# A change to a kernel

A Trainium2 kernel in raw Bass. Each change is traced through the code before it is run; then its result is given, and at the end why.

## The inputs

From the reference program:

~~~python
D_MODEL = 2048
BATCH = 1
SEQ = 512
DEPTH = 2
DEC_BATCH = 8
DEC_SEQ = 4
PAST_LEN = 2048
PAGE_SIZE = 128
N_A_LAYERS = DEPTH // 2
N_B_LAYERS = DEPTH - N_A_LAYERS
CONV_WIDTH = 3
CONV_DIM = D_MODEL
N_HEADS = 8
HEAD_DIM = D_MODEL // (2 * N_HEADS)
V_DIM = 2 * HEAD_DIM
QK_DIM = N_HEADS * 2 * HEAD_DIM
ATTN_DIM = N_HEADS * V_DIM
ROT_DIM = HEAD_DIM // 4
ROPE_THETA = 500000.0
Q_BLOCK = 128
EPS = 1e-6
LAMBDA_INITS = tuple(0.8 - 0.6 * math.exp(-0.3 * (N_A_LAYERS + j)) for j in range(N_B_LAYERS))
kernel_name = 'yoco_shortconv_diffattn_step'
_drawn_inputs = setup_inputs
def setup_inputs(seed: int = 0) -> dict:
    key = jax.random.key(seed)
    ks = jax.random.split(key, 20)
    f32 = jnp.float32
    n_pages = PAST_LEN // PAGE_SIZE
    n_used = DEC_BATCH * n_pages
    n_phys = n_used + max(1, n_used // 4)
    def nrm(k, shape, scale):
        return jax.random.normal(k, shape, f32) * scale
    def gain(k, shape):
        return 1.0 + 0.02 * jax.random.normal(k, shape, f32)
    page_table = jax.random.permutation(ks[0], n_phys)[:n_used].reshape(DEC_BATCH, n_pages).astype(jnp.int32)
    return {
        'x_prompt': nrm(ks[1], (BATCH, SEQ, D_MODEL), 1.0),
        'x_sample': nrm(ks[2], (DEC_BATCH, DEC_SEQ, D_MODEL), 1.0),
        'state_conv': nrm(ks[3], (N_A_LAYERS, DEC_BATCH, CONV_WIDTH - 1, CONV_DIM), 1.0),
        'cache_k': nrm(ks[4], (n_phys, PAGE_SIZE, N_HEADS, 2, HEAD_DIM), 1.0),
        'cache_v': nrm(ks[5], (n_phys, PAGE_SIZE, N_HEADS, V_DIM), 1.0),
        'page_table': page_table,
        'norm_a': gain(ks[6], (N_A_LAYERS, D_MODEL)),
        'w_in_a': nrm(ks[7], (N_A_LAYERS, D_MODEL, 4 * CONV_DIM), D_MODEL ** -0.5),
        'conv_w': nrm(ks[8], (N_A_LAYERS, CONV_WIDTH, CONV_DIM), CONV_WIDTH ** -0.5),
        'w_out_a': nrm(ks[9], (N_A_LAYERS, CONV_DIM, D_MODEL), CONV_DIM ** -0.5),
        'norm_kv': gain(ks[10], (D_MODEL,)),
        'w_kv': nrm(ks[11], (D_MODEL, QK_DIM + ATTN_DIM), D_MODEL ** -0.5),
        'k_norm': gain(ks[12], (HEAD_DIM,)),
        'norm_b': gain(ks[13], (N_B_LAYERS, D_MODEL)),
        'w_in_b': nrm(ks[14], (N_B_LAYERS, D_MODEL, QK_DIM + ATTN_DIM), D_MODEL ** -0.5),
        'q_norm': gain(ks[15], (N_B_LAYERS, HEAD_DIM)),
        'lam': nrm(ks[16], (N_B_LAYERS, 4, HEAD_DIM), 0.1),
        'subln_w': gain(ks[17], (N_B_LAYERS, V_DIM)),
        'w_out_b': nrm(ks[18], (N_B_LAYERS, ATTN_DIM, D_MODEL), ATTN_DIM ** -0.5),
    }
def setup_inputs(seed=0):
    import zlib
    import numpy as np
    out = dict(_drawn_inputs(seed))
    spreads = {}
    factors = {'norm_kv': 2.833, 'k_norm': 3.044, 'norm_b': 5.992, 'q_norm': 8.0, 'subln_w': 8.0}
    for name, (base, spread) in spreads.items():
        noise = np.random.default_rng([zlib.crc32(name.encode()), seed]).standard_normal(out[name].shape)
        drawn = base * np.exp(spread * noise) if base else spread * noise
        out[name] = __import__('jax').numpy.asarray(drawn.astype(out[name].dtype))
    for name, factor in factors.items():
        out[name] = (out[name] * factor).astype(out[name].dtype)
    return out
~~~

## The kernel

This version passes the check below. Parts that the changes do not touch are left out, as marked.

~~~python
import math
from contextlib import ExitStack
import concourse.bass as bass
from concourse import mybir
F32 = mybir.dt.float32
F32R = mybir.dt.float32r
I32 = mybir.dt.int32
ALU = mybir.AluOpType
ACT = mybir.ActivationFunctionType
AX = mybir.AxisListType
ds = bass.ds
P = 128
D = 2048
KT = D // P
SEQ = 512
NSEQ, NEW = 8, 4
CONV = 3
H = 8
HC = 2 * H
# ... lines 20 to 22 left out
NPG = 16
PAST = NPG * PAGE
G = 2
GP = SEQ // G
GS = NSEQ * NEW // G
# ... lines 28 to 30 left out
ROT = HD // 4
# ... lines 32 to 41 left out
class Chain:
    def __init__(self, eng, sem, base=0):
        self.eng, self.sem, self.base, self.n = eng, sem, base, 0
    def link(self, ins):
        ins.then_inc(self.sem, 1)
        self.n += 1
        self.eng.wait_ge(self.sem, self.base + self.n)
# ... lines 49 to 57 left out
def project_hi(pe, m, s, out, xh, xl):
    for k in range(KT):
        for x in (xh, xl):
            for g in range(G):
                pe.matmul(out[:, g, 0:GT], m.WH[s][:, k * P:(k + 1) * P], x[:, k * T + g * GT:k * T + (g + 1) * GT],
                          start=(k == 0 and x is xh), stop=False, skip_group_check=True)
def project_lo(pe, m, s, out, xh):
    for k in range(KT):
        for g in range(G):
            last = pe.matmul(out[:, g, 0:GT], m.WL[s][:, k * P:(k + 1) * P], xh[:, k * T + g * GT:k * T + (g + 1) * GT],
                             start=False, stop=(k == KT - 1), skip_group_check=True)
    return last
def rsqrt(act, step, at, total, n, m, out, out_squared=None):
    act.activation(out, total, ACT.Ln, bias=m.EPSC[0:total.shape[0], 0:1], scale=1.0 / n).then_inc(step, 1)
    act.wait_ge(step, at + 1)
    if out_squared is not None:
        act.activation(out_squared, out, ACT.Exp, scale=-1.0).then_inc(step, 1)
    return act.activation(out, out, ACT.Exp, scale=-0.5).then_inc(step, 1)
def weight_memory(nc, m, ctx, name):
    m.WH = [ctx.enter_context(nc.sbuf_tensor(f"{name}_hi{s}", [P, D], F32R)) for s in range(SLOTS)]
    m.WL = [ctx.enter_context(nc.sbuf_tensor(f"{name}_lo{s}", [P, D], F32R)) for s in range(SLOTS)]
def memory(nc, ctx):
    def sb(name, shape, dt=F32):
        return ctx.enter_context(nc.sbuf_tensor(name, shape, dt))
# ... lines 82 to 89 left out
    m.PS = ctx.enter_context(nc.psum_tensor("psum", [P, 8, 512], F32))
    return m
def read_inputs(nc, m, d, st):
    with ExitStack() as ctx:
        def sb(name, shape, dt=F32):
            return ctx.enter_context(nc.sbuf_tensor(name, shape, dt))
        def sem(name):
            return new_sem(nc, m, name)
        xp = sb("xp_rows", [P, TT, D])
        xs = sb("xs_rows", [GS, G, D])
        srow = sb("state_rows", [GS, D])
# ... lines 101 to 114 left out
        def _(sp):
# ... lines 116 to 128 left out
            for at, src, n in rows:
                sp.dma_start(prow[at:at + n, :], src).then_inc(par_in, 16)
# ... lines 131 to 144 left out
        def _(act):
            for k in range(KT):
# ... lines 147 to 149 left out
                act.activation(grouped(m.XH[:, k * T:(k + 1) * T]), xt, ACT.Copy).then_inc(xh_ready, 1)
# ... lines 151 to 156 left out
            rsqrt(act, act_step, 0, m.PS[:, 6:8, 0:GT], D, m, grouped(m.RS[:, :]), grouped(st.RS2[:, :]))
# ... lines 158 to 202 left out
def conv_in(nc, m, d, st):
    cols = [D, 2 * D, 3 * D, 0]
    NB = 4 * KT
    with ExitStack() as ctx:
        def sb(name, shape, dt=F32):
            return ctx.enter_context(nc.sbuf_tensor(name, shape, dt))
        def sem(name):
            return new_sem(nc, m, name)
        raw = [sb(f"a_raw{s}", [P, D]) for s in range(SLOTS)]
# ... lines 212 to 215 left out
        us = sb("u_sample", [P, NSEQ, CONV - 1 + NEW])
# ... lines 217 to 242 left out
        def _(act):
            def split_hi(j, p):
                act.wait_ge(scaled, j * 4 + (p + 1))
                act.wait_ge(block_done, j * 4 + (p + 1))
                act.activation(m.WH[p % 2][:, :], raw[p % 2][:, :], ACT.Copy).then_inc(hi_ready, 1)
            def body(j, last=False):
# ... lines 249 to 254 left out
                act.activation(lastr[:, :], m.PS[0:18, 6, 0:P], ACT.Copy).then_inc(lr_ready, 1)
# ... lines 256 to 263 left out
                act.activation(st.YH[:, ds(j * T, T)], zs[:, :], ACT.Copy).then_inc(yh_ready, 1)
# ... lines 265 to 271 left out
        def _(dve):
# ... lines 273 to 283 left out
            def body(j, last=False):
# ... lines 285 to 294 left out
                for g in range(G):
                    ins = dve.tensor_tensor(us[:, 4 * g:4 * g + 4, 2:6],
                                            psum[1][:, g, GP:GT].rearrange("p (b t) -> p b t", t=NEW),
                                            cg[:, g * GT + GP:(g + 1) * GT].rearrange("p (b t) -> p b t", t=NEW), ALU.mult)
                    if g == 0:
                        chain.link(ins)
                    else:
                        ins.then_inc(evacuated, 1)
# ... lines 303 to 313 left out
                for g in range(G):
                    cvs = cg[:, g * GT + GP:(g + 1) * GT].rearrange("p (b t) -> p b t", t=NEW)
# ... lines 316 to 356 left out
def conv_out(nc, m, d, st):
    with ExitStack() as ctx:
        def sb(name, shape, dt=F32):
            return ctx.enter_context(nc.sbuf_tensor(name, shape, dt))
        def sem(name):
            return new_sem(nc, m, name)
        raw = [sb(f"o_raw{s}", [P, D]) for s in range(SLOTS)]
# ... lines 364 to 391 left out
        def _(act):
            def split_hi(j, s):
                act.wait_ge(raw_in[s % 2], j * 8 + 16 * (s // 2 + 1))
                act.wait_ge(block_done, j + (s + 1))
                act.activation(m.WH[s % 2][:, :], raw[s % 2][:, :], ACT.Copy).then_inc(hi_ready, 1)
            def body(j, last=False):
                for s in range(2):
# ... lines 399 to 401 left out
                    act.activation(m.XH[:, ds((j + s) * T, T)], x1[s][:, :], ACT.Copy).then_inc(xh_ready, 1)
# ... lines 403 to 414 left out
            rsqrt(act, act_step, 0, m.PS[:, 6:8, 0:GT], D, m, grouped(m.RS[:, :]))
# ... lines 416 to 464 left out
def project_heads(nc, m, d, st, kind):
    w, col0, gain = {"q": (d["w_in_b"][0], 0, GB), "k": (d["w_kv"], 0, GKV), "v": (d["w_kv"], D, GKV), "z": (d["w_in_b"][0], D, GB)}[kind]
# ... lines 467 to 470 left out
    with ExitStack() as ctx:
        def sb(name, shape, dt=F32):
            return ctx.enter_context(nc.sbuf_tensor(f"{kind}_{name}", shape, dt))
        def sem(name):
            return new_sem(nc, m, f"{kind}_{name}")
        raw = [sb(f"raw{s}", [P, D]) for s in range(2)]
# ... lines 477 to 514 left out
        def _(act):
# ... lines 516 to 519 left out
            def split_hi(n, s):
                act.wait_ge(scaled, n + 1)
                act.wait_ge(block_done, n + 1)
                act.activation(m.WH[s][:, :], raw[s][:, :], ACT.Copy).then_inc(hi_ready, 1)
            def store_tile(n, s):
                if scratch is not None:
# ... lines 526 to 528 left out
            def store_rows(n, s, slot_uses):
                if turn:
                    act.wait_ge(turned, n + 3)
                    act.wait_ge(rows_out[s], slot_uses * 32 + 32)
                    act.activation(rows[s][:, :], m.PS[:, 6, :], ACT.Copy).then_inc(rows_ready, 1)
                    act.activation(srows[s][:, :], m.PS[0:GS, 7, 0:G * P], ACT.Copy).then_inc(rows_ready, 1)
# ... lines 535 to 549 left out
            def body(n, s):
# ... lines 551 to 554 left out
                if not isinstance(n, int) or n >= 2:
                    store_tile(n - 2, s)
                    half = (pair_of(n, s) - 1)
                    store_rows(n - 2, s, half)
# ... lines 559 to 581 left out
            for s in range(2):
                act.wait_ge(scratch_out[s], 16 * (N // 2 + 1) if scratch is not None else 16)
                act.wait_ge(rows_out[s], 32 * (N // 2 + 1) if turn else 32)
        @block.vector
        def _(dve):
# ... lines 587 to 591 left out
            def finish(n, s, uses):
# ... lines 593 to 607 left out
                half = ROT // 2
                dve.sem_inc(granted, 1)
                chain.link(dve.stream_shuffle(swap[:, :], t32, [(i + half) % ROT for i in range(ROT)]))
# ... lines 611 to 682 left out
def attention(nc, m, d, st):
    NV = NPG + 1
    keys = [("k", p) for p in range(NPG)]
    values = [("v", p) for p in range(NV)]
    items = keys + values
    NR = st.NR
    last_in = {t % NR: it for t, it in enumerate(items)}
    HQ = HC * NEW
    WQ = H * NEW
    B = 32
    NB = P // B
# ... lines 694 to 716 stand in the diff
        prn = sb("probs_new", [NEW, HQ])
        wtn = sb("weights_new", [NEW, WQ])
        mx, mc, mdiag, mb = sb("max_part", [P, HQ]), sb("max_col", [HQ, 1]), sb("max_diag", [HQ, HQ]), sb("max_row", [P, HQ])
        den, inv = sb("denom", [P, HQ]), sb("inv_denom", [P, HQ])
        mask_new, mask_diag = sb("mask_new", [NEW, NEW]), sb("mask_diag", [P, P])
        pages = sb("page_ids", [1, NSEQ * NPG], I32)
        qh, kh, vh = sb("q_head", [P, 2 * SEQ]), sb("k_head", [P, 2 * SEQ]), sb("v_head", [P, TT * VD])
        zh = sb("z_head", [P, 2 * SEQ])
        pp = sb("prompt_probs", [P, 2 * SEQ])
# ... lines 726 to 728 left out
        ro = sb("o_rms", [P, SEQ])
        orow = sb("o_rows", [WQ, D])
        ost = sb("o_sample", [P, HC * G * GS])
        page_in = [sem(f"page_in{s}") for s in range(NR)]
# ... lines 733 to 739 stand in the diff
            sem("shifted"), sem("exp_ready"), sem("den_ready"), sem("den_sum"), sem("wt_ready"), sem("whi_ready"),
            sem("weights_ready"))
        v_hi, v_lo_pool, v_lo_dve, v_used = sem("v_hi"), sem("v_lo_pool"), sem("v_lo_dve"), sem("v_used")
        olo_ready, orow_ready, o_turned, out_taken = sem("olo_ready"), sem("orow_ready"), sem("o_turned"), sem("out_taken")
        head_in = [sem(f"head_in{n}") for n in range(4)]
        prompt_scored, prompt_maxed, prompt_exp, prompt_w = (sem("prompt_scored"), sem("prompt_maxed"), sem("prompt_exp"),
                                                             sem("prompt_w"))
        prompt_turned, prompt_wt, o_done, o_taken = sem("prompt_turned"), sem("prompt_wt"), sem("o_done"), sem("o_taken")
# ... lines 748 to 751 left out
        block = ctx.enter_context(nc.Block())
        KEYS = [0, 1]
        SMALL = 1
# ... lines 755 to 761 stand in the diff
            first = in_slot(range(NPG), t + NR * len(items))
            eng.wait_ge(page_in[t % NR], r * (16 * len(range(t % NR, len(items), NR))) + 16 * (first + t // NR + 1))
        def key_arrived(eng, i, p):
            if isinstance(i, int):
                eng.wait_ge(page_in[p % NR], 16 * (p // NR + 1))
            else:
                arrived(eng, i - 1, p)
        def value_arrived(eng, r, p):
            t = NPG + p
            if isinstance(r, int):
                before = in_slot(range(NPG), t + NR * len(items)) + (NSEQ - 1) * len(range(t % NR, len(items), NR))
                eng.wait_ge(page_in[t % NR], 16 * (before + in_slot(range(NPG, len(items)), t)))
# ... lines 774 to 791 stand in the diff
            n_phys = d["cache_k"].shape[0]
            cache_k = d["cache_k"].rearrange("n p h c d -> n p (h c d)")
            cache_v = d["cache_v"].rearrange("n p h e -> n p (h e)")
            def load(what, seq, p, s):
                if p < NPG:
                    page = sp.value_load(pages[0:1, ds(seq * NPG + p, 1)], min_val=0, max_val=n_phys - 1)
                    src = (cache_k if what == "k" else cache_v)[ds(page, 1), :, :].rearrange("o p n -> (o p) n")
                    dst = ring[s][:, :]
                else:
                    src = new_v[ds(seq, 1), :, :].rearrange("o t n -> (o t) n")
                    dst = ring[s][0:NEW, :]
                sp.sem_inc(granted, 1)
                sp.dma_start(dst, src).then_inc(page_in[s], 16)
            sp.dma_start(pages[:, :], d["page_table"].rearrange("(o b) p -> o (b p)", o=1)).then_inc(ids_in, 16)
# ... lines 806 to 822 stand in the diff
            for t, (_, p) in enumerate(items):
                if t >= NPG:
                    if t - NR >= NPG:
                        split_done(sp, NSEQ - 1, p - NR)
                    else:
                        split_done(sp, NSEQ - 2, last_in[t % NR][1])
                    load("v", NSEQ - 1, p, t % NR)
        @block.gpsimd
        def _(pool):
            def take_cur(i):
                for dst, src in ((qcur, st.QS), (kcur, st.KS)):
                    pool.tensor_copy(dst[:, :].rearrange("p (m t) -> p m t", t=NEW),
                                     src[:, :].rearrange("p (m t) -> p m t", t=G * GS)[:, :, ds(i * NEW, NEW)]).then_inc(cur_ready, 1)
            pool.sem_inc(v_lo_pool, len(POOL_LO))
            pool.memset(mask_new[:, :], 0.0).then_inc(const_step, 1)
            pool.memset(mask_diag[:, :], 0.0).then_inc(const_step, 1)
            pool.memset(qblk[:, :], 0.0).then_inc(const_step, 1)
            take_cur(0)
            pool.wait_ge(const_step, 3)
            pool.affine_select(out=mask_new[:, :], in_=mask_new[:, :], compare_op=ALU.is_ge, fill=BIG, base=0,
                               pattern=[[1, NEW]], channel_multiplier=-1).then_inc(const_ready, 1)
            pool.affine_select(out=mask_diag[:, :], in_=mask_diag[:, :], compare_op=ALU.is_ge, fill=BIG, base=0,
                               pattern=[[-1, P]], channel_multiplier=1).then_inc(const_ready, 1)
            with pool.Fori(0, NSEQ - 1) as r:
                pool.wait_ge(new_scored, r + 1)
                take_cur(r + 1)
                for p in POOL_LO:
                    take_lo(pool, r, p, v_lo_pool)
            for p in POOL_LO:
                take_lo(pool, NSEQ - 1, p, v_lo_pool)
        @block.scalar
        def _(act):
            def load_head(r):
                act.wait_ge(o_done, r + 1)
                for n, (dst, src) in enumerate(((qh, d["q_scratch"]), (kh, d["k_scratch"]), (zh, d["z_scratch"]))):
                    if n == 2:
                        act.wait_ge(y_ready, r + 1)
                    act.dma_start(dst[:, :].rearrange("p (c t) -> p c t", c=2),
                                  src.rearrange("m p t -> p m t")[:, ds(r * 2, 2), :]).then_inc(head_in[n], 16)
                act.dma_start(vh[:, :].rearrange("p (t e) -> p t e", t=TT),
                              d["new_v_prompt"].rearrange("o (t p) h e -> p (o t) (h e)", p=P)[:, :, ds(r * VD, VD)]
                              ).then_inc(head_in[3], 16)
            def weights_hi(r):
                act.wait_ge(wt_ready, r + 1)
# ... lines 867 to 893 stand in the diff
                n = (qb + 1) * P
                act.wait_ge(prompt_maxed, r * TT + (qb + 1))
                for c in range(2):
                    act.activation(pp[:, c * SEQ:c * SEQ + n], m.PS[:, PSC + c, 0:n], ACT.Exp, scale=SCALE,
                                   bias=pmx[:, c:c + 1], accum_out=pden[:, c:c + 1]).then_inc(prompt_exp, 1)
            def prompt_weights(r, qb):
                act.wait_ge(prompt_turned, r * TT + (qb + 1))
# ... lines 901 to 914 stand in the diff
                rsqrt(act, o_ln, r * 2, m.PS[:, SMALL, 0:SEQ], VD, m, ro[:, :])
                act.wait_ge(v_used, r * NV + 2 * NV)
                act.activation(orow[:, :].rearrange("p (c n) -> p c n", c=4), m.PS[WQ:2 * WQ, 2:6, :], ACT.Copy).then_inc(olo_ready, 1)
                act.wait_ge(y_ready, r + 2)
# ... lines 919 to 932 stand in the diff
            with_values(NSEQ - 1, False)
            act.wait_ge(out_taken, NSEQ + 1)
            act.activation(pr[:, 0:HC * G * GS], ost[:, :], ACT.Square).then_inc(fin_sq, 1)
            act.wait_ge(fin_sum, 1)
            rsqrt(act, fin_r, 0, m.PS[:, 2, 0:H * G * GS], VD, m, ro[:, 0:H * G * GS])
            act.wait_ge(y_out, NSEQ * 16 + 16)
# ... lines 939 to 950 stand in the diff
                dve.tensor_tensor(ws[:, :, WQ:2 * WQ], wt[:, :].rearrange("p (g w) -> p g w", g=NPG),
                                  ws[:, :, 0:WQ].bitcast(F32), ALU.subtract).then_inc(weights_ready, 1)
            def with_keys(i):
                dve.wait_ge(cur_ready, i * 2 + 2)
                for b in range(NB):
                    for c in range(4):
                        ins = dve.tensor_copy(
                            qblk[b * B:(b + 1) * B, :].rearrange("p (m c b q) -> p m c b q", m=HC, c=4, b=8)[:, :, c, b, :],
# ... lines 959 to 979 stand in the diff
                dve.wait_ge(max_turned, i + 1)
                chain.link(dve.tensor_reduce(mc[:, :], m.PS[0:HQ, SMALL, P:2 * P + NEW], AX.X, ALU.max))
                dve.tensor_scalar(mdiag[:, :], m.IDENT[0:HQ, 0:HQ], mc[:, 0:1], None, ALU.mult).then_inc(diag_ready, 1)
            def soft_shift(i, chain):
                dve.wait_ge(max_spread, i + 1)
                chain.link(dve.tensor_copy(mb[:, :], m.PS[:, SMALL, 320:320 + HQ]))
                dve.tensor_tensor(pr3, pr3, mb[:, :].unsqueeze(1).to_broadcast([P, NPG, HQ]), ALU.subtract).then_inc(shifted, 1)
                dve.tensor_tensor(prn[:, :], prn[:, :], mb[0:NEW, :], ALU.subtract).then_inc(shifted, 1)
            def soft_den(i, chain):
                dve.wait_ge(exp_ready, i * 2 + 2)
                dve.tensor_reduce(den[:, :], pr3.rearrange("p g c -> p c g"), AX.X, ALU.add).then_inc(den_ready, 1)
            def soft_weights(i, chain):
                dve.wait_ge(den_sum, i + 1)
                chain.link(dve.reciprocal(inv[:, :], m.PS[:, SMALL, 384:384 + HQ]))
                inv4 = inv[:, :].rearrange("p (h c q) -> p h c q", h=H, c=2)
                chain.link(dve.tensor_scalar(inv4[:, :, 1, :], inv4[:, :, 1, :], m.NLAM[:, 0:1], None, ALU.mult))
                pr4 = pr[:, :].rearrange("p (g h c q) -> p g h c q", g=NPG, h=H, c=2)
                prn4 = prn[:, :].rearrange("p (h c q) -> p h c q", h=H, c=2)
                w4 = wt[:, :].rearrange("p (g h q) -> p g h q", g=NPG, h=H)
                wn4 = wtn[:, :].rearrange("p (h q) -> p h q", h=H)
                dve.tensor_tensor(w4, pr4[:, :, :, 0, :], inv4[:, :, 0, :].unsqueeze(1).to_broadcast([P, NPG, H, NEW]), ALU.mult)
                dve.tensor_tensor(wn4, prn4[:, :, 0, :], inv4[0:NEW, :, 0, :], ALU.mult)
                dve.tensor_tensor(prn4[:, :, 1, :], prn4[:, :, 1, :], inv4[0:NEW, :, 1, :], ALU.mult)
                chain.link(dve.tensor_tensor(pr4[:, :, :, 1, :], pr4[:, :, :, 1, :],
# ... lines 1004 to 1010 stand in the diff
                dve.wait_ge(prompt_scored, r * TT + (qb + 1))
                for c in range(2):
                    dg = m.PS[:, PSC + c, qb * P:n]
                    ins = dve.tensor_tensor(dg, dg, mask_diag[:, :], ALU.add)
                chain.link(ins)
                chain.link(dve.tensor_reduce(pmx[:, :], m.PS[:, PSC:PSC + 2, 0:n], AX.X, ALU.max))
                dve.tensor_scalar(pmx[:, :], pmx[:, :], -SCALE, None, ALU.mult).then_inc(prompt_maxed, 1)
            def prompt_mix(r, qb, chain):
                n = (qb + 1) * P
                dve.wait_ge(prompt_exp, r * (2 * TT) + (2 * qb + 2))
# ... lines 1021 to 1025 left out
            PROMPT_LINKS = 4 * TT + 3
            def with_values(r, nxt):
                soft, prompt = Chain(dve, dve_soft, r * SOFT_LINKS + SOFT_LINKS), Chain(dve, dve_prompt, r * PROMPT_LINKS)
                def step(n):
# ... lines 1030 to 1052 stand in the diff
                dve.wait_ge(y_out, r * 16 + 16)
                dve.tensor_copy(o[:, :].rearrange("p (e t) -> p e t", e=2), m.PS[:, PSC:PSC + 2, :]).then_inc(o_taken, 1)
                dve.wait_ge(head_in[2], r * 16 + 16)
                dve.wait_ge(o_ln, r * 2 + 2)
# ... lines 1057 to 1064 left out
                dve.tensor_tensor(orow[:, :].rearrange("p (c n) -> p c n", c=4), m.PS[0:WQ, 2:6, :],
                                  orow[:, :].rearrange("p (c n) -> p c n", c=4), ALU.add).then_inc(orow_ready, 1)
                dve.wait_ge(o_turned, r + 1)
                for h in range(H):
                    ins = dve.tensor_copy(
                        ost[:, :].rearrange("p (m t) -> p m t", t=G * GS)[:, 2 * h:2 * h + 2, ds(r * NEW, NEW)],
                        m.PS[:, 2, :].rearrange("p (m w) -> p m w", w=WQ)[:, 2 * h:2 * h + 2, h * NEW:(h + 1) * NEW])
                ins.then_inc(out_taken, 1)
            dve.sem_inc(v_lo_dve, len(DVE_LO))
            dve.sem_inc(out_taken, 1)
            dve.sem_inc(y_ready, 1)
            dve.wait_ge(const_step, 3)
# ... lines 1077 to 1083 stand in the diff
                with_values(r, True)
            weights_lo(NSEQ - 1)
            with_values(NSEQ - 1, False)
            tail = Chain(dve, dve_tail)
# ... lines 1088 to 1094 left out
                                                   in1=r3, op0=ALU.mult, op1=ALU.mult))
                tail.link(dve.tensor_tensor(y4[:, :, e, :], y4[:, :, e, :], z4[:, :, e, :], ALU.mult))
        @block.tensor
        def _(pe):
# ... lines 1099 to 1116 stand in the diff
                last.then_inc(new_scored, 1)
            def turn_max(i):
                pe.wait_ge(max_ready, i * 2 + 2)
                pe.sem_inc(wait_taken, 1)
                pe.transpose(m.PS[0:HQ, SMALL, P:2 * P], mx[:, :], m.IDENT[:, :])
                pe.transpose(m.PS[0:HQ, SMALL, 2 * P:2 * P + NEW], prn[:, :], m.IDENT[0:NEW, 0:NEW]).then_inc(max_turned, 1)
            def spread_max(i):
                pe.wait_ge(diag_ready, i + 1)
                pe.matmul(m.PS[:, SMALL, 320:320 + HQ], m.ONES[0:HQ, :], mdiag[:, :], start=True, stop=True).then_inc(max_spread, 1)
            def sum_probs(i):
# ... lines 1127 to 1136 stand in the diff
                    pe.wait_ge(prompt_exp, r * (2 * TT) + 2 * qb)
                for c in range(2):
# ... lines 1139 to 1146 stand in the diff
                    last = pe.transpose(m.PS[:, PWT, kb * P:(kb + 1) * P], pp[:, kb * P:(kb + 1) * P], m.IDENT[:, :])
                last.then_inc(prompt_turned, 1)
            def prompt_out(r):
                pe.wait_ge(prompt_wt, r * TT + TT)
                for e in range(2):
                    for kb in range(TT):
                        last = pe.matmul(m.PS[:, PSC + e, kb * P:SEQ], vh[:, kb * VD + e * P:kb * VD + (e + 1) * P],
                                         pwt[:, kb * SEQ + kb * P:(kb + 1) * SEQ], start=(kb == 0), stop=(kb == TT - 1),
                                         skip_group_check=True)
                last.then_inc(o_done, 1)
            def prompt_squares(r):
                pe.wait_ge(osq_ready, r + 1)
                for e in range(2):
                    last = pe.matmul(m.PS[:, SMALL, :], m.ONES[:, :], pp[:, e * SEQ:(e + 1) * SEQ],
# ... lines 1161 to 1186 stand in the diff
                    if p == 15:
                        prompt_squares(r)
                pe.wait_ge(orow_ready, r + 1)
                pe.sem_inc(wait_taken, 1)
# ... lines 1191 to 1197 stand in the diff
            turn_max(0)
            spread_max(0)
            sum_probs(0)
            with pe.Fori(0, NSEQ - 1) as r:
# ... lines 1202 to 1205 left out
            for e in range(2):
                last = pe.matmul(m.PS[:, 2, 0:H * G * GS], m.ONES[:, :],
                                 pr[:, 0:HC * G * GS].rearrange("p (h e t) -> p h e t", h=H, e=2)[:, :, e, :],
                                 start=(e == 0), stop=(e == 1))
            last.then_inc(fin_sum, 1)
def project_out(nc, m, d, st):
    with ExitStack() as ctx:
        def sb(name, shape, dt=F32):
            return ctx.enter_context(nc.sbuf_tensor(name, shape, dt))
        def sem(name):
            return new_sem(nc, m, name)
        yh, yl = sb("ay_hi", [P, KT * T], F32R), sb("ay_lo", [P, KT * T], F32R)
        raw = [sb(f"f_raw{s}", [P, D]) for s in range(2)]
# ... lines 1219 to 1254 left out
        def _(act):
            def split_hi(n, s, use):
                act.wait_ge(raw_in[s], use * 16 + 16)
                act.wait_ge(block_done, n + 1)
                act.activation(m.WH[s][:, :], raw[s][:, :], ACT.Copy).then_inc(hi_ready, 1)
            def store(n):
                act.wait_ge(turned, n + 3)
                act.wait_ge(rows_out, n * 32 + 32)
                act.activation(rows[:, :], m.PS[:, 6, :], ACT.Copy).then_inc(rows_ready, 1)
                act.activation(srows[:, :], m.PS[0:GS, 7, 0:G * P], ACT.Copy).then_inc(rows_ready, 1)
# ... lines 1265 to 1270 left out
            for g in range(G):
                act.activation(yh[:, :].rearrange("p (k g t) -> p k g t", k=KT, g=G)[:, :, g, GP:GT],
                               st.YS[:, :].rearrange("p (k g t) -> p k g t", k=KT, g=G)[:, :, g, :], ACT.Copy).then_inc(ys_ready, 1)
            for k in range(KT):
                act.wait_ge(y_in[k % 2], 16 * (k // 2 + 1))
                act.activation(grouped(yh[:, k * T:(k + 1) * T])[:, :, 0:GP], ys[k % 2][:, :].rearrange("p (g t) -> p g t", g=G),
                               ACT.Copy).then_inc(yh_ready, 1)
# ... lines 1278 to 1349 left out
def build(nc, d):
    with ExitStack() as ctx:
# ... lines 1352 to 1355 left out
        st.QS, st.KS, st.ZS = (ctx.enter_context(nc.sbuf_tensor(f"{name}_sample", [P, HC * G * GS], F32)) for name in "qkz")
        with ExitStack() as x:
# ... lines 1358 to 1360 left out
            with ExitStack() as a:
                st.RS2 = a.enter_context(nc.sbuf_tensor("rs_squared", [P, T], F32))
                st.STATE = a.enter_context(nc.sbuf_tensor("state", [P, KT * GS], F32))
                read_inputs(nc, m, d, st)
                st.YH = a.enter_context(nc.sbuf_tensor("y_hi", [P, KT * T], F32R))
                st.YL = a.enter_context(nc.sbuf_tensor("y_lo", [P, KT * T], F32R))
# ... lines 1367 to 1374 left out
        st.YS = ctx.enter_context(nc.sbuf_tensor("y_sample", [P, HC * G * GS], F32))
        st.NR = 7
# ... lines 1377 to 1382 left out
_OUTS = [('y_prompt', (1, SEQ, D)), ('y_sample', (NSEQ, NEW, D)), ('new_k_prompt', (1, SEQ, H, 2, HD)),
         ('new_v_prompt', (1, SEQ, H, VD)), ('new_conv_prompt', (1, 1, CONV - 1, D)),
         ('new_k_sample', (NSEQ, NEW, H, 2, HD)), ('new_v_sample', (NSEQ, NEW, H, VD)),
         ('new_conv_sample', (1, NSEQ, CONV - 1, D))]
def _rope_tables():
    import numpy as np
    inv = np.float32(THETA) ** (-np.arange(0, ROT, 2, dtype=np.float32) / np.float32(ROT))
    sample = PAST + np.tile(np.arange(NEW), NSEQ // G)
# ... lines 1391 to 1417 left out
~~~

## The check

Each version is built for the chip and then run in the instruction-level simulator with its race detector on. The run must end, and the outputs must be finite and agree with the reference within bounds. A version can fail by a data race, a semaphore race, a deadlock, NaN or inf, wrong values, a read of memory that it has not written, or a refusal by the build. The simulator fills memory that was never written with NaN and refuses most reads of bytes that still belong to an earlier tile. The race detector takes semaphore waits and drains, with what follows from them, as order. Queue order serves between TensorE's matmuls and transposes, except in the row-tile case below; on another engine it does not order a compute instruction's write after an earlier compute instruction's read, whatever the distance. It also counts as data races, when nothing orders them, two engines on one PSUM bank and 32-partition quadrant, reads included; two matmuls from different row tiles of one tiling mode into one bank and quadrant; and two Pool instructions in which different Q7 cores both read or both write the same 16 partitions, the cores being counted from each operand's start partition. A wait on an engine's compute instruction covers its earlier compute instructions. Most reads of SBUF or PSUM bytes last written under another tensor's name are refused, padding included.

## Change 1, to the kernel above

~~~diff
--- before.py
+++ after.py
@@ -694,23 +694,25 @@
     NCH = D // B
     GRP = 2
     NG = NPG // GRP
-    NPARTS = 2
-    PART = [p % NPARTS for p in range(NV)]
-    DVE_LO = [1, 3, 6, 8, 11, 13]
-    POOL_LO = [p for p in range(NV) if p not in DVE_LO]
+    WHOLE = [2, 6, 10, 14]
+    DVE_LO = [5, 9, 13]
+    POOL_LO = [p for p in range(NV) if p not in DVE_LO + WHOLE]
+    NPARTS = 3
+    PART = {p: n % NPARTS for n, p in enumerate(sorted(DVE_LO + POOL_LO))}
     with ExitStack() as ctx:
         def sb(name, shape, dt=F32):
             return ctx.enter_context(nc.sbuf_tensor(name, shape, dt))
         def sem(name):
             return new_sem(nc, m, name)
         ring = [sb(f"ring{s}", [P, D]) for s in range(NR)]
-        ktg = [sb(f"keys_turned{g}", [P, GRP * D]) for g in range(2)]
+        kth = [sb(f"keys_turned{f}", [P, GRP * D // 2]) for f in range(2)]
         v_hi_of = [sb(f"value_hi{s}", [P, D], F32R) for s in range(NPARTS)]
         v_lo_of = [sb(f"value_lo{s}", [P, D], F32R) for s in range(NPARTS)]
         qblk = sb("q_blocks", [P, NCH * B])
         sct = [sb(f"scores_turned{n}", [P, 2 * GRP * NB * B]) for n in range(2)]
         pr = sb("probs", [P, NPG * HQ])
         wt = sb("weights", [P, NPG * WQ])
+        wtf = sb("weights_whole", [P, len(WHOLE) * WQ])
         wst = sb("weights_hi_lo", [P, NPG * 2 * WQ], F32R)
         wstn = sb("weights_new_hi_lo", [NEW, 2 * WQ], F32R)
         qcur, kcur = sb("q_cur", [P, HQ]), sb("k_cur", [P, HQ])
@@ -733,7 +735,8 @@
         ids_in, granted = sem("ids_in"), sem("b_granted")
         const_ready, const_step = sem("const2_ready"), sem("const2_step")
         cur_ready, qblk_ready = sem("cur_ready"), sem("qblk_ready")
-        kt_ready, group_scored, sct_ready, moved = sem("kt_ready"), sem("group_scored"), sem("sct_ready"), sem("moved")
+        kt_ready, half_scored, sct_ready, moved = sem("kt_ready"), sem("half_scored"), sem("sct_ready"), sem("moved")
+        moved_last = sem("moved_last")
         new_scored, max_ready, max_turned, diag_ready, max_spread = (sem("new_scored"), sem("max_ready"), sem("max_turned"),
                                                                      sem("diag_ready"), sem("max_spread"))
         shifted, exp_ready, den_ready, den_sum, wt_ready, whi_ready, weights_ready = (
@@ -755,7 +758,7 @@
         PWT = 0
         OUT = m.PS[:, 2:6, :]
         PSC = 6
-        NEWS = 6
+        NEWS = 0
         def in_slot(some, t):
             return len([u for u in some if u % NR == t % NR and u <= t])
         def arrived(eng, r, t):
@@ -774,18 +777,31 @@
             else:
                 arrived(eng, r, t)
         def split_done(eng, r, p):
+            if p in WHOLE:
+                eng.wait_ge(v_used, r * NV + (NV + p + 1))
             for by, sem_ in ((POOL_LO, v_lo_pool), (DVE_LO, v_lo_dve)):
                 if p in by:
                     eng.wait_ge(sem_, r * len(by) + (len(by) + by.index(p) + 1))
+        def page_turned(eng, i, p):
+            eng.wait_ge(kt_ready, i * (2 * NPG) + (p // GRP * 2 * GRP + GRP + p % GRP + 1))
         def rows_of(p):
             return slice(0, P if p < NPG else NEW)
         def take_lo(eng, r, p, signal):
-            eng.wait_ge(v_hi, r * NV + (p + 1))
+            eng.wait_ge(v_hi, r * len(PART) + (sorted(PART).index(p) + 1))
             rows = rows_of(p)
             eng.tensor_tensor(v_lo_of[PART[p]][rows, :], ring[(NPG + p) % NR][rows, :], v_hi_of[PART[p]][rows, :].bitcast(F32),
                               ALU.subtract).then_inc(signal, 1)
         def chunks(tile):
-            return tile[:, :].rearrange("p (g c j) -> p g c j", g=GRP, c=NCH)
+            return tile[:, :].rearrange("p (g c j) -> p g c j", g=GRP, c=NCH // 2)
+        def move_scores(i, quad, blocks, put):
+            for b in blocks:
+                for a in range(4):
+                    src = sct[quad % 2][a * B:(a + 1) * B, :].rearrange("p (g n s r) -> p n g s r", g=2, n=4, s=GRP)
+                    dst = pr[b * B:(b + 1) * B, quad * 4 * HQ:(quad + 1) * 4 * HQ].rearrange(
+                        "p (g s n a q) -> p n g s a q", g=2, s=GRP, n=4, a=4)
+                    for g in range(2):
+                        ins = put(dst[:, :, g, :, a, :], src[:, :, g, :, b * NEW:(b + 1) * NEW])
+            return ins
         @block.sync
         def _(sp):
             new_v = d["new_v_sample"].rearrange("b t h e -> b t (h e)")
@@ -806,17 +822,17 @@
             sp.wait_ge(ids_in, 16)
             for _, p in keys:
                 if p >= NR:
-                    sp.wait_ge(kt_ready, p - NR + 1)
+                    page_turned(sp, 0, p - NR)
                 load("k", 0, p, p % NR)
             with sp.Fori(0, NSEQ - 1) as r:
                 for t, (what, p) in enumerate(items):
                     s = t % NR
                     if t == 0:
-                        sp.wait_ge(kt_ready, r * NPG + NPG)
+                        page_turned(sp, r, NPG - 1)
                     if t < NR:
                         split_done(sp, r - 1, last_in[s][1])
                     elif items[t - NR][0] == "k":
-                        sp.wait_ge(kt_ready, r * NPG + (NPG + t - NR + 1))
+                        page_turned(sp, r + 1, items[t - NR][1])
                     else:
                         split_done(sp, r, items[t - NR][1])
                     load(what, r + 1 if what == "k" else r, p, s)
@@ -867,27 +883,21 @@
                 act.activation(wstn[:, 0:WQ], wtn[:, :], ACT.Copy)
                 act.activation(wst[:, :].rearrange("p (g w) -> p g w", g=NPG)[:, :, 0:WQ],
                                wt[:, :].rearrange("p (g w) -> p g w", g=NPG), ACT.Copy).then_inc(whi_ready, 1)
-            def move_scores(i, quad):
+            def move(i, quad, blocks=range(NB)):
                 act.wait_ge(sct_ready, i * NG + (2 * quad + 2))
-                for b in range(NB):
-                    for a in range(4):
-                        src = sct[quad % 2][a * B:(a + 1) * B, :].rearrange("p (g n s r) -> p n g s r", g=2, n=4, s=GRP)
-                        dst = pr[b * B:(b + 1) * B, quad * 4 * HQ:(quad + 1) * 4 * HQ].rearrange(
-                            "p (g s n a q) -> p n g s a q", g=2, s=GRP, n=4, a=4)
-                        for g in range(2):
-                            ins = act.activation(dst[:, :, g, :, a, :], src[:, :, g, :, b * NEW:(b + 1) * NEW], ACT.Copy)
-                ins.then_inc(moved, 1)
+                move_scores(i, quad, blocks, lambda out, in_: act.activation(out, in_, ACT.Copy)).then_inc(moved, 1)
             def softmax_exp(i):
                 act.wait_ge(shifted, i * 2 + 2)
                 act.activation(pr[:, :], pr[:, :], ACT.Exp, scale=SCALE).then_inc(exp_ready, 1)
                 act.activation(prn[:, :], prn[:, :], ACT.Exp, scale=SCALE).then_inc(exp_ready, 1)
             def value_hi(r, p):
                 value_arrived(act, r, p)
-                earlier = [q for q in range(p) if PART[q] == PART[p]]
+                same = [q for q in PART if PART[q] == PART[p]]
+                earlier = [q for q in same if q < p]
                 if earlier:
                     act.wait_ge(v_used, r * NV + (NV + earlier[-1] + 1))
                 else:
-                    act.wait_ge(v_used, r * NV + (max(q for q in range(NV) if PART[q] == PART[p]) + 1))
+                    act.wait_ge(v_used, r * NV + (same[-1] + 1))
                 rows = rows_of(p)
                 act.activation(v_hi_of[PART[p]][rows, :], ring[(NPG + p) % NR][rows, :], ACT.Copy).then_inc(v_hi, 1)
             def prompt_exps(r, qb):
@@ -901,14 +911,30 @@
                 act.activation(pwt[:, :].rearrange("p (b t) -> p b t", b=TT)[:, 0:qb + 1, qb * P:(qb + 1) * P],
                                m.PS[:, PWT, 0:(qb + 1) * P].rearrange("p (b t) -> p b t", t=P), ACT.Copy).then_inc(prompt_wt, 1)
             def with_values(r, nxt):
-                for p in range(NV):
-                    value_hi(r, p)
-                    if p in (2, 5, 8, 11):
-                        prompt_exps(r, p // 3)
-                    if p in (3, 6, 9, 12):
-                        prompt_weights(r, p // 3 - 1)
-                    if p == 7 and nxt:
-                        softmax_exp(r + 1)
+                def hi(*these):
+                    for p in these:
+                        value_hi(r, p)
+                hi(0, 1, 3)
+                if nxt:
+                    move(r + 1, 3, (0, 1))
+                prompt_exps(r, 0)
+                hi(4)
+                prompt_weights(r, 0)
+                hi(5)
+                prompt_exps(r, 1)
+                hi(7)
+                prompt_weights(r, 1)
+                prompt_exps(r, 2)
+                hi(8)
+                if nxt:
+                    softmax_exp(r + 1)
+                hi(9)
+                prompt_exps(r, 3)
+                hi(11, 12)
+                prompt_weights(r, 2)
+                hi(13)
+                prompt_weights(r, 3)
+                hi(15, 16)
                 act.wait_ge(o_taken, r + 1)
                 act.activation(pp[:, :], o[:, :], ACT.Square).then_inc(osq_ready, 1)
                 act.wait_ge(osq_sum, r + 1)
@@ -919,14 +945,15 @@
                 act.dma_start(d["y_scratch"].rearrange("m p t -> p m t")[:, ds(r * 2, 2), :],
                               o[:, :].rearrange("p (e t) -> p e t", e=2)).then_inc(y_out, 16)
             act.sem_inc(y_out, 16)
-            for quad in range(4):
-                move_scores(0, quad)
+            for quad in range(3):
+                move(0, quad)
+            move(0, 3, (0, 1))
             softmax_exp(0)
             with act.Fori(0, NSEQ - 1) as r:
                 load_head(r)
                 weights_hi(r)
-                for quad in range(4):
-                    move_scores(r + 1, quad)
+                for quad in range(3):
+                    move(r + 1, quad)
                 with_values(r, True)
             load_head(NSEQ - 1)
             weights_hi(NSEQ - 1)
@@ -939,12 +966,14 @@
         @block.vector
         def _(dve):
             def turn_scores(i, g):
-                dve.wait_ge(group_scored, i * NG + (g + 3))
+                dve.wait_ge(half_scored, i * (2 * NG) + (2 * g + 4))
                 if g >= 4 and g % 2 == 0:
                     dve.wait_ge(moved, i * 4 + (g // 2 - 1))
                 w = 4 * GRP * B
                 dve.transpose(sct[(g // 2) % 2][:, (g % 2) * w:(g % 2 + 1) * w], m.PS[:, KEYS[g % 2], 0:w]).then_inc(sct_ready, 1)
             def weights_lo(r):
+                dve.tensor_copy(wtf[:, :].rearrange("p (g w) -> p g w", w=WQ),
+                                wt[:, :].rearrange("p (g w) -> p g w", w=WQ)[:, WHOLE[0]:NPG:4, :])
                 dve.wait_ge(whi_ready, r + 1)
                 ws = wst[:, :].rearrange("p (g w) -> p g w", g=NPG)
                 dve.tensor_tensor(wstn[:, WQ:2 * WQ], wtn[:, :], wstn[:, 0:WQ].bitcast(F32), ALU.subtract)
@@ -959,21 +988,28 @@
                             qcur[c * B:(c + 1) * B, :].rearrange("p (m q) -> p m q", m=HC))
                 ins.then_inc(qblk_ready, 1)
                 for g in range(NG):
-                    for p in range(g * GRP, (g + 1) * GRP):
-                        key_arrived(dve, i, p)
-                        dve.wait_ge(group_scored, i * NG + (g + 1))
-                        dve.transpose(ktg[g % 2][:, (p % GRP) * D:(p % GRP + 1) * D], ring[p % NR][:, :]).then_inc(kt_ready, 1)
+                    for half in range(2):
+                        for p in range(g * GRP, (g + 1) * GRP):
+                            key_arrived(dve, i, p)
+                            dve.wait_ge(half_scored, i * (2 * NG) + (2 * g + half + 1))
+                            n = D // 2
+                            dve.transpose(kth[half][:, (p % GRP) * n:(p % GRP + 1) * n],
+                                          ring[p % NR][:, half * n:(half + 1) * n]).then_inc(kt_ready, 1)
                     if g >= 1:
                         turn_scores(i, g - 1)
                     if g == 1 and not isinstance(i, int):
                         weights_lo(i - 1)
                 turn_scores(i, NG - 1)
             pr3 = pr[:, :].rearrange("p (g c) -> p g c", c=HQ)
-            def soft_max(i, chain):
+            def soft_new(i, chain):
                 dve.wait_ge(new_scored, i + 1)
                 dve.tensor_tensor(prn[:, :].rearrange("p (m q) -> p m q", q=NEW),
                                   m.PS[0:NEW, NEWS, 0:HQ].rearrange("p (m q) -> p m q", q=NEW),
                                   mask_new[:, :].unsqueeze(1).to_broadcast([NEW, HC, NEW]), ALU.add).then_inc(max_ready, 1)
+            def soft_max(i, chain):
+                dve.wait_ge(sct_ready, i * NG + NG)
+                move_scores(i, 3, (2, 3), dve.tensor_copy).then_inc(moved_last, 1)
+                dve.wait_ge(moved_last, i + 1)
                 dve.wait_ge(moved, i * 4 + 4)
                 dve.tensor_reduce(mx[:, :], pr3.rearrange("p g c -> p c g"), AX.X, ALU.max).then_inc(max_ready, 1)
             def soft_diag(i, chain):
@@ -1004,7 +1040,7 @@
                                              inv4[:, :, 1, :].unsqueeze(1).to_broadcast([P, NPG, H, NEW]), ALU.mult))
                 dve.tensor_tensor(wn4, wn4, prn4[:, :, 1, :], ALU.add)
                 dve.tensor_tensor(w4, w4, pr4[:, :, :, 1, :], ALU.add).then_inc(wt_ready, 1)
-            SOFT = [soft_max, soft_diag, soft_shift, soft_den, soft_weights]
+            SOFT = [soft_new, soft_max, soft_diag, soft_shift, soft_den, soft_weights]
             SOFT_LINKS = 5
             def prompt_max(r, qb, chain):
                 n = (qb + 1) * P
@@ -1030,23 +1066,21 @@
                     if nxt:
                         SOFT[n](r + 1, soft)
                 step(0)
-                take_lo(dve, r, 1, v_lo_dve)
                 prompt_max(r, 0, prompt)
-                take_lo(dve, r, 3, v_lo_dve)
                 step(1)
                 prompt_mix(r, 0, prompt)
+                step(2)
                 prompt_max(r, 1, prompt)
-                take_lo(dve, r, 6, v_lo_dve)
-                step(2)
+                take_lo(dve, r, 5, v_lo_dve)
                 prompt_mix(r, 1, prompt)
-                take_lo(dve, r, 8, v_lo_dve)
+                step(3)
                 prompt_max(r, 2, prompt)
-                step(3)
                 prompt_mix(r, 2, prompt)
-                take_lo(dve, r, 11, v_lo_dve)
+                take_lo(dve, r, 9, v_lo_dve)
+                step(4)
                 prompt_max(r, 3, prompt)
-                step(4)
                 prompt_mix(r, 3, prompt)
+                step(5)
                 take_lo(dve, r, 13, v_lo_dve)
                 assert not nxt or soft.n == SOFT_LINKS
                 dve.wait_ge(o_done, r + 2)
@@ -1077,7 +1111,7 @@
             dve.wait_ge(const_ready, 2)
             with_keys(0)
             first_soft = Chain(dve, dve_soft)
-            for n in range(5):
+            for n in range(len(SOFT)):
                 SOFT[n](0, first_soft)
             with dve.Fori(0, NSEQ - 1) as r:
                 with_keys(r + 1)
@@ -1099,18 +1133,20 @@
             def with_keys(i):
                 pe.wait_ge(qblk_ready, i + 1)
                 for g in range(NG):
-                    pe.wait_ge(kt_ready, i * NPG + GRP * (g + 1))
                     if g >= 2:
                         pe.wait_ge(sct_ready, i * NG + (g - 1))
-                    for a in range(4):
-                        for n in range(4):
-                            hc = 4 * n + a
-                            for c in range(4):
-                                last = pe.matmul(m.PS[a * B:(a + 1) * B, KEYS[g % 2], n * GRP * B:(n + 1) * GRP * B],
-                                                 qblk[:, (hc * 4 + c) * B:(hc * 4 + c + 1) * B],
-                                                 chunks(ktg[g % 2])[:, :, hc * 4 + c, :],
-                                                 start=(c == 0), stop=(c == 3), skip_group_check=True)
-                    last.then_inc(group_scored, 1)
+                    for half in range(2):
+                        pe.wait_ge(kt_ready, i * (2 * NPG) + 2 * GRP * g + GRP * (half + 1))
+                        for a in range(4):
+                            for n in (2 * half, 2 * half + 1):
+                                hc = 4 * n + a
+                                for c in range(4):
+                                    last = pe.matmul(m.PS[a * B:(a + 1) * B, KEYS[g % 2], n * GRP * B:(n + 1) * GRP * B],
+                                                     qblk[:, (hc * 4 + c) * B:(hc * 4 + c + 1) * B],
+                                                     chunks(kth[half])[:, :, (hc * 4 + c) % (NCH // 2), :],
+                                                     start=(c == 0), stop=(c == 3), skip_group_check=True)
+                        last.then_inc(half_scored, 1)
+                pe.wait_ge(sct_ready, i * NG + (NG - 1))
                 for hc in range(HC):
                     last = pe.matmul(m.PS[0:NEW, NEWS, hc * NEW:(hc + 1) * NEW], kcur[:, hc * NEW:(hc + 1) * NEW],
                                      qcur[:, hc * NEW:(hc + 1) * NEW], start=True, stop=True)
@@ -1127,10 +1163,8 @@
                 pe.wait_ge(den_ready, i + 1)
                 pe.matmul(m.PS[:, SMALL, 384:384 + HQ], m.ONES[:, :], den[:, :], start=True, stop=False)
                 pe.matmul(m.PS[:, SMALL, 384:384 + HQ], m.ONES[0:NEW, :], prn[:, :], start=False, stop=True).then_inc(den_sum, 1)
-            def prompt_scores(r, qb, nxt):
+            def prompt_scores(r, qb):
                 if qb == 0:
-                    if nxt:
-                        pe.wait_ge(max_ready, r * 2 + 3)
                     for n in (0, 1, 3):
                         pe.wait_ge(head_in[n], r * 16 + 16)
                 else:
@@ -1139,8 +1173,10 @@
                     last = pe.matmul(m.PS[:, PSC + c, 0:(qb + 1) * P], qh[:, c * SEQ + qb * P:c * SEQ + (qb + 1) * P],
                                      kh[:, c * SEQ:c * SEQ + (qb + 1) * P], start=True, stop=True)
                 last.then_inc(prompt_scored, 1)
-            def prompt_turn(r, qb):
+            def prompt_turn(r, qb, nxt):
                 pe.wait_ge(prompt_w, r * TT + (qb + 1))
+                if qb == 0 and nxt:
+                    pe.wait_ge(max_ready, r * 2 + 3)
                 if qb:
                     pe.wait_ge(prompt_wt, r * TT + qb)
                 for kb in range(qb + 1):
@@ -1161,26 +1197,34 @@
                                      start=(e == 0), stop=(e == 1))
                 last.then_inc(osq_sum, 1)
             def with_values(r, nxt):
+                prompt_scores(r, 0)
                 pe.wait_ge(weights_ready, r + 1)
                 pe.wait_ge(out_taken, r + 1)
                 for p in range(NV):
-                    split_done(pe, r, p)
-                    w = wst[:, p * 2 * WQ:(p + 1) * 2 * WQ] if p < NPG else wstn[:, :]
-                    for c in range(4):
-                        for part in (v_hi_of, v_lo_of):
-                            last = pe.matmul(OUT[0:2 * WQ, c, :], w, part[PART[p]][rows_of(p), c * 512:(c + 1) * 512],
-                                             start=(p == 0 and part is v_hi_of), stop=(p == NPG and part is v_lo_of),
-                                             skip_group_check=True)
+                    if p in WHOLE:
+                        value_arrived(pe, r, p)
+                        w = wtf[:, WHOLE.index(p) * WQ:(WHOLE.index(p) + 1) * WQ]
+                        for c in range(4):
+                            last = pe.matmul(OUT[0:WQ, c, :], w, ring[(NPG + p) % NR][:, c * 512:(c + 1) * 512],
+                                             start=False, stop=False, skip_group_check=True)
+                    else:
+                        split_done(pe, r, p)
+                        w = wst[:, p * 2 * WQ:(p + 1) * 2 * WQ] if p < NPG else wstn[:, :]
+                        for c in range(4):
+                            for part in (v_hi_of, v_lo_of):
+                                last = pe.matmul(OUT[0:2 * WQ, c, :], w, part[PART[p]][rows_of(p), c * 512:(c + 1) * 512],
+                                                 start=(p == 0 and part is v_hi_of), stop=(p == NPG and part is v_lo_of),
+                                                 skip_group_check=True)
                     last.then_inc(v_used, 1)
-                    if p in (0, 3, 6, 9):
-                        prompt_scores(r, p // 3, nxt)
-                    if p in (2, 5, 8, 11):
-                        prompt_turn(r, p // 3)
                     if p == 1 and nxt:
                         turn_max(r + 1)
+                    if p in (2, 5, 8):
+                        prompt_scores(r, (2, 5, 8).index(p) + 1)
+                    if p in (3, 6, 10, 12):
+                        prompt_turn(r, (3, 6, 10, 12).index(p), nxt)
                     if p == 4 and nxt:
                         spread_max(r + 1)
-                    if p == 10 and nxt:
+                    if p == 9 and nxt:
                         sum_probs(r + 1)
                     if p == 13:
                         prompt_out(r)
@@ -1191,7 +1235,7 @@
                 for t in range(HC):
                     last = pe.transpose(m.PS[:, 2, t * WQ:(t + 1) * WQ], orow[:, t * P:(t + 1) * P], m.IDENT[0:WQ, 0:WQ])
                 last.then_inc(o_turned, 1)
-            pe.sem_inc(group_scored, 2)
+            pe.sem_inc(half_scored, 2)
             pe.sem_inc(o_done, 1)
             pe.sem_inc(v_used, NV)
             with_keys(0)
~~~

### Trace

1. Hunks in order.
- Constants: `WHOLE`, `DVE_LO`, `POOL_LO`, `NPARTS = 3`, and `PART` as a dict. `ktg` becomes the half-size `kth`; new tile `wtf`.
- Semaphores: `group_scored` becomes `half_scored`; `moved_last` is new. `NEWS` moves from PSUM bank 6 to bank 0.
- Helpers: `split_done`, `page_turned`, `take_lo`, `chunks`, shared `move_scores`.
- SP: waits use `page_turned`.
- ACT: `move`, `value_hi`, and a new order in `with_values`; quad 3 is moved only for blocks 0 and 1.
- DVE: `turn_scores` wait, `wtf` copy, half-page transposes, `soft_new` split from `soft_max`, new step order.
- PE: key matmuls by halves, new-key scores in bank 0, `prompt_scores(r, 0)` first, whole-page matmuls from `ring`, and new places for `prompt_scores` and `prompt_turn`.

2. Key counts. `kt_ready` gains 32 per sequence. Page p's second half is increment `4*(p//2) + 2 + p%2 + 1`, which is what `page_turned` waits for. PE waits `32i + 4g + 2*(half+1)`, which covers the pair in that half. `half_scored` starts at 2. DVE waits `16i + 2g + half + 1`: at i=0, g=0 this is 1 and 2. At g=1, half 0 it is 3, the first half scored. At i=1, g=0 it is 17, which is (0, 7, 0) plus the initial 2. `turn_scores` waits `16i + 2g + 4`, both halves. The counts close.

3. Key indices. `kth` holds 2048 columns = 2 pages * 32 chunks * 32. Half 0 uses hc 0..7, chunks 0..31; half 1 uses hc 8..15, chunks 32..63, modulo 32. Each (quadrant, n) group finishes before the next `start` in its quadrant, so cleared bits do no harm. The bank is reused after `sct_ready` reaches `8i + g - 1`, group g-2 turned.

4. Can bank 0 collide between the new scores and turned groups? The last bank-0 group is g=6, and `pe.wait_ge(sct_ready, i * NG + (NG - 1))` waits for its transpose. The next bank-0 writer is `prompt_turn(r, 0)`, which waits `max_ready >= 2r + 3`, exactly `soft_new(r+1)`. Closed. `prompt_scores(r, 0)` in banks 6 and 7 follows the previous `orow_ready` wait on PE, and DVE issues that increment after its `o_taken` copy. Closed there too.

5. `wtf`: four groups 2, 6, 10, 14 of 32 columns fill its 128 columns. DVE reads `wt` before the `whi_ready` wait; is its own earlier write ordered? In the loop, `turn_scores(i, 0)` waits for halves whose PE matmuls waited on later DVE transposes, so the write is covered. After the loop, the `o_turned` wait covers it. PE waits `weights_ready`, whose increment is on a later DVE instruction. The fp32 matmul on 32 output partitions uses `start=False` after p=0 set the bits in quadrants 0 and 1, as the Trainium skill's PSUM page describes, so it adds.

6. Value splitting. The split pages are 0, 1, 3, 4, 5, 7, 8, 9, 11, 12, 13, 15, 16: 13, matching the `hi` calls and the `v_hi` base. Buffers go 0, 1, 2, 0, 1, 2 and so on. `value_hi(r, 4)` waits for v_used of page 0, and page 16 for page 12. A first use waits `17r + same[-1] + 1`, the previous round. For ring reuse, `split_done(sp, r-1, 10)` waits `17r + 11`, which is PE's p=10 of round r-1 with the initial 17. Closed.

7. `pr` quad 3: ACT writes partitions 0..63 and DVE 64..127. DVE waits `sct_ready` 8i+8, then `moved_last` i+1 and `moved` 4i+4 before the maximum. `sct[1]` is therefore free for the next sequence. `SOFT_LINKS` stays 5: one each in `soft_diag` and `soft_shift`, three in `soft_weights`.

8. Can the new order deadlock? PE runs scores0, p0, p1, turn_max, p2, scores1, p3, turn0. ACT's `hi(0, 1, 3)` and `move` let DVE pass `soft_max`; exps0 needs only max0. Then hi4, weights0 and hi5 follow turn0; p5 follows DVE's lo5; scores2 follows exps1; turn1 follows mix1. DVE's max2 follows scores2, exps2 follows max2, p8 and scores3 follow; softmax_exp follows shift; p9 follows lo9. den, sum_probs, max3, exps3, turn2, weights2, p13 and prompt_out each have their inputs. No cycle appears.

9. Is `pp` still protected between prompt blocks? ACT writes it in `prompt_exps`: `act.activation(pp[:, c * SEQ:c * SEQ + n], ...)`, guarded by `act.wait_ge(prompt_maxed, r * TT + (qb + 1))`. PE reads it in `prompt_turn`: `pe.transpose(m.PS[:, PWT, ...], pp[:, kb * P:(kb + 1) * P], ...)`, incrementing `prompt_turned`. Only `prompt_weights` makes ACT wait `prompt_turned`.
For qb=0, ACT runs exps0, weights0, exps1, so turn0 is complete before exps1. For qb=1 it runs weights1, then exps2. Both close.
For qb=2 the new order is `prompt_exps(r, 2)`, `hi(8)`, `softmax_exp`, `hi(9)`, `prompt_exps(r, 3)`, `hi(11, 12)`, `prompt_weights(r, 2)`. The wait `prompt_turned >= 4r + 3` comes after exps3.

10. Does another wait stand between turn2 and exps3? Exps3 at r=0 needs `prompt_maxed >= 4`. DVE's max3 comes after mix2 and needs `prompt_scored >= 4`. PE issues `prompt_scores(r, 3)` after p=8. `prompt_turn(r, 2)` is at p=10, later on PE. DVE's step 4 needs `exp_ready`, from ACT's softmax_exp, which precedes exps3. ACT's `hi(9)` waits `v_used` for page 5 only. None follows turn2. In the other direction, turn2 waits `prompt_w >= 3` (mix2) and `prompt_wt >= 2` (weights1), neither of which follows exps3.
Exps3 has n=512, so it writes `pp[:, 0:512]`; turn2 reads `pp[:, 0:384]`. These are the same SBUF bytes, ACT write against PE read, with no order. The left-out lines of `prompt_mix` are DVE's, and PE is past scores3 when it can release max3, so they would order this only by waiting on turn2; nothing printed suggests it. The removed order had exps3 at p=11 after weights2 at p=9, and that wait is lost.

11. Remaining places. Space: keys give back 16 KiB per partition, the third split pair takes 16 KiB, and `wtf` adds 512 bytes; the total cannot be formed. The DVE copies have one SBUF input each, so shifted quadrants are legal. `pwt` is written by weights2 and weights3 in order.

12. Forecast: counts, banks and slots of the halves and whole pages hold, and no deadlock precedes. The fault is in every round, r=0 first: `prompt_exps(r, 3)` overwrites `pp` with nothing ordering it after `prompt_turn(r, 2)`. Wrong prompt values may also follow, but the race detector should report the unordered pair first.

Verdict before the run: it fails with a data race (chance of passing: 5 in 100).

### Result

The version failed with a data race.

~~~text
RaceCondition: Single-core race (core 0)
WRITE(prompt_probs) without proper synchronization with prior op READ(prompt_probs) which is PE instruction #15368, but this WRITE is only synchronized with PE instructions through #15353.
Prior Instruction I-9053 :  PE Matmult wait:S[prompt_wt]>=R[PE_tmp_8993] out=[dt.float32@psum_set:[[4096, 128], [1, 128]]] in=[dt.float32@ident_set:[[128, 128], [1, 128]], dt.float32@prompt_probs_set:[[1024, 128], [1, 128]]] start_tensor_calc=True stop_tensor_calc=True is_transpose=True tile_size=(128, 128) tile_position=(0, 0) 
Current Instruction I-6808 : ACT Activation wait:S[prompt_maxed]>=R[Activation_tmp_6805] out=[dt.float32@prompt_probs_set:[[1024, 128], [1, 512]], dt.float32@prompt_denom_set:[[2, 128], [1, 1]]] in=[dt.float32@psum_set+3072:[[4096, 128], [1, 512]], dt.float32@prompt_max_set:[[2, 128], [1, 1]], 0.08838834764831845, 0] func=ActivationFunctionType.Exp  update:S[prompt_exp]++1
~~~

## Trying a fix

Steps 9 and 10 of the trace found this fault. The WRITE(prompt_probs) of 512 columns is ACT's `prompt_exps(r, 3)`; the PE Matmult with `is_transpose=True` that reads it at instruction #15368 belongs to `prompt_turn(r, 2)`, and ACT is synchronized with PE only through #15353.

~~~diff
--- before.py
+++ after.py
@@ -930,7 +930,7 @@
                     softmax_exp(r + 1)
                 hi(9)
-                prompt_exps(r, 3)
                 hi(11, 12)
                 prompt_weights(r, 2)
+                prompt_exps(r, 3)
                 hi(13)
                 prompt_weights(r, 3)
~~~

`prompt_weights(r, 2)` now waits `prompt_turned >= 4r + 3` before `prompt_exps(r, 3)` writes. Turn2 needs mix2, weights1 and pages through 10, none of which follows exps3; `hi(11, 12)` needs only pages 7 and 8 used. Turn3 after p=12 still gets exps3 before `hi(13)`. Counts and space stay as they are. The remaining risk is a second fault that this race hid, likely small. Chance of passing: 87 in 100.

The patched version passed the check.

The run confirms that the moved call removes the race and that no second fault shows in the check; the patched version was not run on a chip. The patch cures the fault and gives up an overlap: block 3's exponential no longer precedes `hi(11, 12)` and ACT's wait for turn2. "`hi(11, 12)` needs only pages 7 and 8 used" is false: `value_arrived` also makes ACT wait for pages 11 and 12.

## Why change 1 failed

The rule, that two engines' accesses to the same SBUF bytes, at least one of them a write, need an order that follows from semaphore waits or drains, rests on the check's text. Before the change `prompt_weights` 2 ran at p=9 and `prompt_exps` 3 at p=11, so its `prompt_turned` wait protected `pp`. The Trainium skill's architecture overview also calls unsynchronised access to one memory a real hazard. A chip could therefore transpose block 3's values for block 2; not run.

The trace in hindsight. The forecast was right. Steps 9 and 10 decided it, and they hold. Step 8 wrongly lists `hi(4)` among the calls that follow turn0: ACT issues it before `prompt_weights(r, 0)`, and it waits only for its page to arrive and for `v_used` of page 0. The finding of no deadlock is unaffected.

Step 4 is incomplete. "The next bank-0 writer is `prompt_turn(r, 0)`" leaves out i=0, where the loop's key scores likely come next (its body is left out). There `turn_max(0)` already makes PE wait for `max_ready` 2, after `soft_new`.

Step 10 rested on the left-out lines of `prompt_mix`; the message settles that they give no order. Step 11's space doubt is settled too, since the version was built and ran. The patched version's pass supports steps 2 to 7, whose lines it keeps unchanged; only the place of block 3's exponential differs.

To carry over. When the calls in an engine's stream are reordered, list for each shared buffer which call holds the wait, direct or through another engine, that orders its last reader, and check that this call still comes before the next overwrite, block by block.
